# A change to a kernel

A Trainium2 kernel in Tile. Each change is traced through the code before it is run; then its result is given, and at the end why.

## The inputs

From the reference program:

~~~python
D_MODEL = 1024
BATCH = 1
SEQ = 512
DEPTH = 1
N_MEM = 256
BLOCK = 128
FOX_HEADS = 8
FOX_HD = 64
SWA_HEADS = 8
SWA_KV_HEADS = 2
SWA_HD = 64
WINDOW = 128
MEM_HEADS = 4
MEM_HD = 128
N_BRANCH = 3
PEER_HEADS = 8
N_KEYS = 128
N_EXPERTS = N_KEYS * N_KEYS
PEER_QD = 256
PEER_TOPK = 16
PEER_CHUNK = 128
EPS = 1e-6
NEG_INF = -1e30
FOX_W = FOX_HEADS * FOX_HD
SWA_W = SWA_HEADS * SWA_HD
SWA_KV_W = SWA_KV_HEADS * SWA_HD
MEM_W = MEM_HEADS * MEM_HD
IN_WIDTHS = (FOX_W, FOX_W, FOX_W, FOX_HEADS, SWA_W, SWA_KV_W, SWA_KV_W, MEM_W, N_BRANCH * D_MODEL)
IN_COLS = 3 * FOX_W + FOX_HEADS + SWA_W + 2 * SWA_KV_W + MEM_W + N_BRANCH * D_MODEL
kernel_name = 'hybrid_fox_swa_mem_peer_block'
_drawn_inputs = setup_inputs
def setup_inputs(seed: int = 0) -> dict:
    key = jax.random.key(seed)
    ks = jax.random.split(key, 25)
    L = DEPTH
    D = D_MODEL
    def nrm(k, shape, scale):
        return scale * jax.random.normal(k, shape, jnp.float32)
    return {
        'x': nrm(ks[0], (BATCH, SEQ, D), 1.0),
        'mem': nrm(ks[1], (BATCH, N_MEM, D), 1.0),
        'norm1_g': 1.0 + nrm(ks[2], (L, D), 0.02),
        'w_in': nrm(ks[3], (L, D, IN_COLS), D ** -0.5),
        'b_gate': nrm(ks[4], (L, N_BRANCH * D), 0.02),
        'b_forget': 2.0 + nrm(ks[5], (L, FOX_HEADS), 0.5),
        'fox_q_g': 1.0 + nrm(ks[6], (L, FOX_HD), 0.02),
        'fox_k_g': 1.0 + nrm(ks[7], (L, FOX_HD), 0.02),
        'swa_q_g': 1.0 + nrm(ks[8], (L, SWA_HD), 0.02),
        'swa_k_g': 1.0 + nrm(ks[9], (L, SWA_HD), 0.02),
        'swa_sinks': nrm(ks[10], (L, SWA_HEADS), 0.5),
        'mem_norm_g': 1.0 + nrm(ks[11], (L, D), 0.02),
        'w_mem_kv': nrm(ks[12], (L, D, 2 * MEM_W), D ** -0.5),
        'mem_q_g': 1.0 + nrm(ks[13], (L, MEM_HD), 0.02),
        'mem_k_g': 1.0 + nrm(ks[14], (L, MEM_HD), 0.02),
        'w_fox_o': nrm(ks[15], (L, FOX_W, D), FOX_W ** -0.5),
        'w_swa_o': nrm(ks[16], (L, SWA_W, D), SWA_W ** -0.5),
        'w_mem_o': nrm(ks[17], (L, MEM_W, D), MEM_W ** -0.5),
        'w_out': nrm(ks[18], (L, D, D), D ** -0.5),
        'norm2_g': 1.0 + nrm(ks[19], (L, D), 0.02),
        'w_peer_q': nrm(ks[20], (L, D, PEER_HEADS * PEER_QD), D ** -0.5),
        'peer_keys1': nrm(ks[21], (L, PEER_HEADS, N_KEYS, PEER_QD // 2), (PEER_QD // 2) ** -0.5),
        'peer_keys2': nrm(ks[22], (L, PEER_HEADS, N_KEYS, PEER_QD // 2), (PEER_QD // 2) ** -0.5),
        'peer_u': nrm(ks[23], (L, N_EXPERTS, D), D ** -0.5),
        'peer_v': nrm(ks[24], (L, N_EXPERTS, D), (PEER_HEADS * PEER_TOPK) ** -0.5),
    }
def setup_inputs(seed=0):
    import zlib
    import numpy as np
    out = dict(_drawn_inputs(seed))
    spreads = {}
    factors = {'norm1_g': 6.286,
     'b_gate': 8.0,
     'fox_q_g': 8.0,
     'fox_k_g': 8.0,
     'swa_q_g': 8.0,
     'swa_k_g': 8.0,
     'swa_sinks': 105.589,
     'mem_norm_g': 8.0,
     'mem_q_g': 8.0,
     'mem_k_g': 8.0,
     'norm2_g': 47.834}
    for name, (base, spread) in spreads.items():
        noise = np.random.default_rng([zlib.crc32(name.encode()), seed]).standard_normal(out[name].shape)
        drawn = base * np.exp(spread * noise) if base else spread * noise
        out[name] = jnp.asarray(drawn.astype(out[name].dtype))
    for name, factor in factors.items():
        out[name] = (out[name] * factor).astype(out[name].dtype)
    return out
~~~

## The kernel

This version passes the check below. Parts that the changes do not touch are left out, as marked.

~~~python
from contextlib import ExitStack
import concourse.bass as bass
import concourse.tile as tile
from concourse import mybir
from concourse._compat import with_exitstack
F32 = mybir.dt.float32
F32R = mybir.dt.float32r
BF16 = mybir.dt.bfloat16
I32 = mybir.dt.int32
U32 = mybir.dt.uint32
AF = mybir.ActivationFunctionType
OP = mybir.AluOpType
AX = mybir.AxisListType
S, D, NB, KC = 512, 1024, 4, 8
NMEM = 256
EPS = 1e-6
TOPK = 16
PH = 8
NK = 128
NJ = PH * TOPK
NC = 64
GROUPS = ((0,), (1, 2, 3))
BIG = 3
DENSE = (2, 3)
ND = len(DENSE)
TD = 128 * ND
FIRST_U, COVER, DURING, AFTER = 8, 24, 25, 0
KEPT = FIRST_U + COVER
SPILT = (128 - KEPT) // 2
AMONG, UNWEIGHED = 1.0, 14
LAG = FIRST_U + COVER + DURING + AFTER
GA_LATE = 6
URING = 6
VFAR = 3
PLAIN_ROWS, V_EARLY = 12, 5
GQ_AT, GQ_PARTS = 1, 4
RAW_MORE = 5
STEPS_U = 4
SPARE, STEPS_N = 4, 0.8
AHD = 3
GSPLIT = 4
GT = 4
TG = 16
GK = 8
WSLOT = 4 * 264
AHEAD, ROWS_IN, MORE = 4, 5, 2
LATER = 400
PACE = {"search": 9.0, "choose": 8.0, "rows": 3.5}
EARLY_ROWS, PER_ROW = 176, 4.6
@with_exitstack
def tile_block(ctx: ExitStack, tc: tile.TileContext, t: dict, out: bass.AP):
    nc = tc.nc
    V, A, PE, G = nc.vector, nc.scalar, nc.tensor, nc.gpsimd
    consts = ctx.enter_context(tc.tile_pool(name="consts", bufs=1))
    big = ctx.enter_context(tc.tile_pool(name="big", bufs=1))
    small = ctx.enter_context(tc.tile_pool(name="small", bufs=4))
    psum = ctx.enter_context(tc.tile_pool(name="psum", bufs=2, space=bass.MemoryType.PSUM))
    dram = ctx.enter_context(tc.tile_pool(name="dram", bufs=1, space=bass.MemoryType.DRAM))
    wp = ctx.enter_context(tc.tile_pool(name="wp", bufs=3))
    ep = ctx.enter_context(tc.tile_pool(name="ep", bufs=1, side="right"))
    BANKS = {"mm": 2, "tg": 1, "tp": 2, "sc": 2, "acc": 1}
    def bank(tag):
        return psum.tile([128, 512], F32, tag=tag, name=tag, bufs=BANKS[tag])
    side, credit, inside, pace = [iter(())], [0.0], [False], ["search"]
    def pump(part=1.0):
        if inside[0]:
            return
        inside[0] = True
        credit[0] += part * PACE[pace[0]]
        while credit[0] > 0:
            if pace[0] == "search":
                cost = next(side[0], None)
            else:
                with tc.high_priority(-LATER):
                    cost = next(side[0], None)
            if cost is None:
                credit[0] = 0.0
                break
            credit[0] -= cost
        inside[0] = False
    due, share = [0.0], [0.0]
    early, loads = [], [0]
    def load_raw(src, n):
        loads[0] += 1
        pool = early[0] if early and loads[0] % (RAW_MORE + 3) >= 3 else wp
        raw = pool.tile([128, WSLOT], F32, tag="raw", name="raw")
        fill(raw, src, n)
        return raw
    def fill(raw, src, n):
        if len(src.shape) == 3:
            nc.sync.dma_start(raw[:, :n].rearrange("p (c w) -> p c w", c=src.shape[0]), src.rearrange("c p w -> p c w"))
        else:
            nc.sync.dma_start(raw[:, :n], src)
    def load(src, n, w, fetch=None):
        pump()
        raw = (fetch or load_raw)(src, n * w)
        hi = wp.tile([128, WSLOT], F32R, tag="whi", name="whi")
        A.copy(hi[:, :n * w], raw[:, :n * w])
        return raw[:, :n * w], hi[:, :n * w], n, src.shape[0] if len(src.shape) == 3 else 1
    def rest(loaded, pool):
        raw, hi, n, c = loaded
        w = raw.shape[1]
        lo = wp.tile([128, WSLOT], F32R, tag="wlo", name="wlo")[:, :w]
        due[0] += pool
        if due[0] >= 1.0:
            due[0] -= 1.0
            G.tensor_tensor(lo, raw, hi.bitcast(F32), op=OP.subtract)
        else:
            V.tensor_sub(lo, raw, hi.bitcast(F32))
        if c > 1:
            return [x.rearrange("p (c n w) -> p n c w", c=c, n=n) for x in (hi, lo)]
        return [x.rearrange("p (n w) -> p n w", n=n) for x in (hi, lo)]
    def load_split(src, n, w, pool=None, fetch=None):
        return rest(load(src, n, w, fetch), share[0] if pool is None else pool)
    def split(hi, lo, src):
        A.copy(hi, src)
        V.tensor_sub(lo, src, hi.bitcast(F32))
    def mm3(ps, l, r, first=True, last=True):
        (lh, ll), (rh, rl) = l, r
        PE.matmul(ps, lh, rh, start=first, stop=False)
        PE.matmul(ps, lh, rl, start=False, stop=False)
        PE.matmul(ps, ll, rh, start=False, stop=last)
    def small_f(n, tag, bufs=None):
        return small.tile([128, n], F32, tag=tag, name=tag, **({"bufs": bufs} if bufs else {}))
    def wide(tag, nb, dt=F32):
        slot = big.tile([128, (1 if tag == "mg0" else BIG) * D], dt, tag=tag, name=tag)
        return slot[:, :nb * D]
    def by_token(x):
        return x.rearrange("p (b d) -> p b d", d=D)
    def by_k(x):
        return x.rearrange("p (k s) -> p k s", k=KC)
    def chunks(x):
        return [x[:, k] for k in range(x.shape[1])]
    def pair(nb):
        return [by_k(wide(tag, nb, F32R)) for tag in ("hhi", "hlo")]
    xg = by_token(wide("mg0", 1))
    cst = consts.tile([128, 5, 128], F32, name="cst")
    for hf in range(2):
# ... lines 139 to 141 left out
    gcol = consts.tile([128, 46], F32, name="gcol")
    nc.sync.dma_start(gcol, t["g_cols"])
    g1, g2, gm = gcol[:, 0:8], gcol[:, 8:16], gcol[:, 16:24]
    g_fq, g_fk, g_sq, g_sk, g_mq, g_mk = (gcol[:, 24 + i:25 + i] for i in range(6))
    eps = consts.tile([128, 24], F32, name="eps")
    V.memset(eps, EPS)
    mhalf = consts.tile([128, 24], F32, name="mhalf")
    V.memset(mhalf, -0.5)
    def rsqrt_mean(ss, n, size):
        v = small.tile([128, 24], F32, tag="rsv", name="rsv")[:, :n]
        y = small.tile([128, 24], F32, tag="rsy", name="rsy")[:, :n]
        V.scalar_tensor_tensor(v, ss, 1.0 / size, eps[:, :n], op0=OP.mult, op1=OP.add)
        G.tensor_tensor(y, v, mhalf[:, :n], op=OP.pow)
        return y
    def squares(x, dst):
        junk = big.tile([128, D], BF16, tag="junk", name="junk")
        A.activation(junk[:, :x.shape[1]], x, AF.Square, accum_out=dst)
    def new_sums(parts):
        return small.tile([128, BIG, 4], F32, tag="sums", name="sums", bufs=2)[:, :, :parts]
    def factors(sums, nb):
        ss = small_f(BIG, "rss", 2)[:, :nb]
        V.reduce_sum(ss, sums[:, :nb], axis=AX.X)
        return rsqrt_mean(ss, nb, D)
    def diagonals(r, nb):
        dg = small.tile([128, BIG, 128], F32, tag="dg", name="dg", bufs=1)
        for b in range(nb):
            A.activation(dg[:, b], ident, AF.Copy, scale=r[:, b:b + 1])
        return dg
    def turn(xs, g, hi, lo, dg=None, tags=("tp", "sc")):
        w = 128 * len(xs)
        for dc in range(KC):
            ps = bank(tags[dc % len(tags)])
            for b, x in enumerate(xs):
                dst, src = ps[:, b * 128:(b + 1) * 128], x[:, dc * 128:(dc + 1) * 128]
                if dg is None:
                    PE.transpose(dst, src, ident)
                else:
                    PE.matmul(dst, src, dg[:, b], start=True, stop=True)
            A.activation(hi[dc], ps[:, :w], AF.Copy, scale=g[:, dc:dc + 1])
            if lo:
                V.scalar_tensor_tensor(lo[dc], ps[:, :w], g[:, dc:dc + 1], hi[dc].bitcast(F32),
                                       op0=OP.mult, op1=OP.subtract)
    def norm_t(xs, sums, g, hi, lo, tags=("tp", "sc")):
        turn(xs, g, hi, lo, diagonals(factors(sums, len(xs)), len(xs)), tags)
    xsum = new_sums(2)
    for hf in range(2):
        squares(xg[:, 0, hf * 512:(hf + 1) * 512], xsum[:, 0, hf:hf + 1])
    first_w = [load_raw(t["w_skvf"][half], 4 * 264) for half in range(2)]
    nc.sync.dma_start(cst[:, 1:], t["c_mats"][:, 1:])
    pre = ExitStack()
    pp = pre.enter_context(tc.tile_pool(name="pp", bufs=2))
    hT = [chunks(by_k(x)) for x in (ep.tile([128, D], F32R, tag="own", name="own"),
                                    pp.tile([128, D], F32R, name="ownlo", bufs=1))]
    norm_t([xg[:, 0]], xsum, g1, *hT)
    identb = consts.tile([128, 128], BF16, name="identb")
    V.tensor_copy(identb, ident)
    hb = consts.tile([128, 24], F32, name="hb")
    nc.sync.dma_start(hb, t["b_gate_cols"])
    hbh = consts.tile([128, 24], F32, name="hbh")
# ... lines 201 to 204 left out
    grow = consts.tile([128, 16], F32, name="grow")
    rows = t["g_rows"]
    nc.sync.dma_start(grow, bass.AP(tensor=rows.tensor, offset=rows.offset, ap=[[0, 128], [1, 16]]))
    b_forget, sinks = grow[:, 0:8], grow[:, 8:16]
    causb = consts.tile([128, 128], BF16, name="causb")
    V.tensor_copy(causb, caus)
    nsink = consts.tile([128, 8], F32, name="nsink")
    V.tensor_scalar(nsink, sinks, -1.0, None, op0=OP.mult)
    distb = pp.tile([128, 256], BF16, name="distb", bufs=1)
    slope = pp.tile([128, 8, 128], BF16, name="slope", bufs=1)
    raw = wp.tile([128, WSLOT], F32, tag="raw", name="raw")
    nc.sync.dma_start(raw[:, :256], t["c_dist"])
    V.tensor_copy(distb, raw[:, :256])
    for h in range(8):
        A.mul(slope[:, h], ident, 2.0 ** -(h + 1))
    def gemm_nat(lhs, src, n, nb, use, more=None, fetch=None):
        w = [load_split(src[half], 4, n, fetch=fetch) for half in range(2)]
        for b in range(nb):
            ps = bank("mm")[:, :n]
            tok = slice(b * 128, (b + 1) * 128)
            for dc in range(KC):
                wh, wl = (x[:, dc % 4] for x in w[dc // 4])
                mm3(ps, (lhs[0][dc][:, tok], lhs[1][dc][:, tok]), (wh, wl), dc == 0, dc == KC - 1 and not more)
            if more:
                PE.matmul(ps, ones, more, start=False, stop=True)
            use(b, ps)
    def gemm_plain(lhs, src, n, use, fetch):
        ps = bank("mm")[:, :n]
        for half in range(2):
            pump()
            raw = fetch(src[half], 4 * n)
            if len(src[half].shape) == 3:
                w = raw[:, :4 * n].rearrange("p (c k w) -> p k c w", c=src[half].shape[0], k=4)
            else:
                w = raw[:, :4 * n].rearrange("p (k w) -> p k w", k=4)
            for k in range(4):
                dc = 4 * half + k
                PE.matmul(ps, lhs[dc], w[:, k], start=dc == 0, stop=dc == KC - 1)
        use(0, ps)
    def halves(two):
        return two[:, :, :512], two[:, :, 512:]
    def gemm_tr(h, src):
        w = load_split(src, 8, 128)
        ps = bank("mm")[:, :h[0][0].shape[1]]
        for dc in range(KC):
            mm3(ps, (w[0][:, dc], w[1][:, dc]), (h[0][dc], h[1][dc]), dc == 0, dc == KC - 1)
        return ps
    def heads(lhs, src, nb, nh, hd, pad=0, n=None, also=None, fetch=None):
        z = pp.tile([128, BIG, 4 * 66], F32, tag="qn", name="qn")
        z = z[:, :nb, :nh * (hd + pad)].rearrange("p b (h d) -> p b h d", h=nh)
        ss = small_f(BIG * 4, "hss")[:, :nb * nh]
        def use(b, ps):
            A.copy(z[:, b, :, :hd], ps[:, :nh * hd].rearrange("p (h d) -> p h d", h=nh))
            sq = pp.tile([128, 256], F32, tag="sq", name="sq")[:, :nh * hd]
            A.square(sq, ps[:, :nh * hd])
            V.reduce_sum(ss[:, b * nh:b * nh + nh], sq.rearrange("p (h d) -> p h d", h=nh), axis=AX.X)
            if also:
                also(b, ps)
        gemm_nat(lhs, src, n or nh * hd, nb, use, fetch=fetch)
        r = rsqrt_mean(ss, nb * nh, hd)
        for b in range(nb):
            if nb < BIG:
                V.tensor_mul(z[:, b, :, :hd], z[:, b, :, :hd],
                             r[:, b * nh:b * nh + nh, None].to_broadcast([128, nh, hd]))
                continue
            for h in range(nh):
                A.activation(z[:, b, h, :hd], z[:, b, h, :hd], AF.Copy, scale=r[:, b * nh + h:b * nh + h + 1])
        return z
    def tr_heads(dst, qn, g, pieces):
        nb = qn.shape[1]
        w = 128 * nb
        per = 512 // w
        for n, i0 in enumerate(range(0, len(pieces), per)):
            ps = bank(("tg", "tp")[n % 2])
            some = pieces[i0:i0 + per]
            k = some[0](0).shape[1]
            for i, f in enumerate(some):
                for b in range(nb):
                    PE.transpose(ps[:k, i * w + b * 128:i * w + (b + 1) * 128], f(b), ident)
            A.activation(dst[:k, i0:i0 + len(some)], ps[:k, :len(some) * w].rearrange("p (i s) -> p i s", s=w),
                         AF.Copy, scale=g[:k])
    def p_t(p, tiles):
        ps = bank("tp")
        for i in range(tiles):
            PE.transpose(ps[:, i * 128:(i + 1) * 128], p[:, i * 128:(i + 1) * 128], ident)
        pT = pp.tile([128, 512], F32, tag="pT", name="pT")
        A.copy(pT[:, :tiles * 128], ps[:, :tiles * 128])
        return pT
    def new_p():
        return pp.tile([128, 512], F32, tag="p", name="p")
    def new_oT(g):
        return tuple(pp.tile([128, 4, BIG * 128], F32R, tag=n, name=n, bufs=1)[:, :, :128 * len(GROUPS[g])]
                     for n in ("ohi", "olo"))
    def finish(oT, po, den, nh, hd, i0, lb):
        w = nh * hd
        V.reciprocal(den, den)
        o = pp.tile([128, 512], F32, tag="o", name="o", bufs=1)
        V.tensor_mul(o[:, :w].rearrange("p (h d) -> p h d", h=nh), po[:, :w].rearrange("p (h d) -> p h d", h=nh),
                     den[:, :, None].to_broadcast([128, nh, hd]))
        ps = bank("tp")
        for i in range(w // 128):
            PE.transpose(ps[:, i * 128:(i + 1) * 128], o[:, i * 128:(i + 1) * 128], ident)
        dst = slice(i0, i0 + w // 128), slice(lb * 128, (lb + 1) * 128)
        split(oT[0][:, dst[0], dst[1]], oT[1][:, dst[0], dst[1]], ps[:, :w].rearrange("p (u t) -> p u t", t=128))
    sv = pp.tile([128, NB, 128], F32, name="sv", bufs=1)
    skT = pp.tile([128, 1, S], F32, name="skT", bufs=1)
    xf = consts.tile([128, NB, 8], F32, name="xf")
    cum = consts.tile([128, NB, 8], F32, name="cum")
    def skvf(g, hT):
        bl = GROUPS[g]
        nb = len(bl)
        bs = slice(bl[0], bl[0] + nb)
        def also(b, ps):
            A.copy(sv[:, bl[b]], ps[:, 128:256])
            V.tensor_add(xf[:, bl[b]], ps[:, 256:264], b_forget)
        skn = heads(hT, t["w_skvf"], nb, 2, 64, n=264, also=also, fetch=(lambda src, n: first_w.pop(0)) if g == 0 else None)
        tr_heads(skT[:, :, bl[0] * 128:(bl[0] + nb) * 128], skn, g_sk,
                 [lambda b: skn[:, b].rearrange("p h d -> p (h d)")])
        ab = small.tile([128, BIG, 8], F32, tag="ab", name="ab", bufs=2)[:, :nb]
        A.activation(ab, xf[:, bs], AF.Abs)
        A.activation(ab, ab, AF.Exp, scale=-1.0)
        A.activation(ab, ab, AF.Ln, bias=1.0)
        V.scalar_tensor_tensor(xf[:, bs], xf[:, bs], 0.0, ab, op0=OP.min, op1=OP.subtract)
        ps = bank("tg")
        for i, b in enumerate(bl):
            for j in range(b):
                PE.matmul(ps[:, i * 8:i * 8 + 8], ones, xf[:, j], start=j == 0, stop=False)
            PE.matmul(ps[:, i * 8:i * 8 + 8], tri, xf[:, b], start=b == 0, stop=True)
        V.tensor_copy(cum[:, bs].rearrange("p b h -> p (b h)"), ps[:, :nb * 8])
    def memory():
        mx = by_token(wide("mg1", 2))
        for b in range(2):
            nc.sync.dma_start(mx[:, b], t["mem"][b * 128:(b + 1) * 128])
        mT = [chunks(big.tile([128, BIG * D], F32R, tag=tag, name="mT")[:, :KC * NMEM].rearrange(
# ... lines 339 to 348 left out
    mkT = pp.tile([128, 4, NMEM], F32, name="mkT", bufs=1)
    mv = pp.tile([128, 2, 512], F32, name="mv", bufs=1)
    fkT, fv = {}, {}
    def new_q(g):
        return pp.tile([128, 4, BIG * 128], F32, tag="qT", name="qT", bufs=1)[:, :, :128 * len(GROUPS[g])]
    def fox_qkv(g, c, hT):
# ... lines 355 to 357 left out
        if g == 0:
            fkT[c] = pp.tile([128, 4, S], F32, tag="kT", name="kT")
            fv[c] = pp.tile([128, NB, 256], F32, tag="v", name="v")
# ... lines 361 to 390 left out
    def window_q(g, hT):
        qT = new_q(g)
        qs = [heads(hT, t["w_nat"][6 + c], len(GROUPS[g]), 4, 64) for c in range(2)]
        for c, qn in enumerate(qs):
            tr_heads(qT[:, 2 * c:2 * c + 2], qn, g_sq,
                     [lambda b, i=i: qn[:, b, 2 * i:2 * i + 2, :].rearrange("p h d -> p (h d)") for i in range(2)])
        return qT
# ... lines 398 to 427 left out
    def memory_q(g, hT):
        qT = new_q(g)
        qs = [heads(hT, t["w_nat"][8 + c], len(GROUPS[g]), 2, 128) for c in range(2)]
        for c, qn in enumerate(qs):
            tr_heads(qT[:, 2 * c:2 * c + 2], qn, g_mq, [lambda b, h=h: qn[:, b, h, :] for h in range(2)])
        return qT
# ... lines 434 to 454 left out
    def new_g(w):
        return pp.tile([128, BIG * 128], F32, tag="g", name="g", bufs=KC)[:, :w]
    def gates(g, i, hT, ccs=range(4)):
        gs = []
        for cc in ccs:
            c0 = 8 * i + 2 * cc
            if len(GROUPS[g]) == 1:
                bias = pp.tile([128, 256], F32, tag="sq", name="bias")
# ... lines 463 to 474 left out
        def gated(dst, g, ps):
            if i == 0:
                V.scalar_tensor_tensor(dst, g, 1.0, ps, op0=OP.add, op1=OP.mult)
            else:
                V.scalar_tensor_tensor(g, g, 1.0, ps, op0=OP.add, op1=OP.mult)
                V.tensor_add(dst, dst, g)
# ... lines 481 to 495 left out
    def mixers(g, hT):
# ... lines 497 to 520 left out
        mT = [by_k(ep.tile([128, D], F32, tag="own", name="own"))] if nb == 1 else pair(nb)
        if nb == 1:
            for q in range(2):
                ps = bank("tp")
                for i in range(4):
                    PE.transpose(ps[:, i * 128:(i + 1) * 128], merged[:, (4 * q + i) * 128:(4 * q + i + 1) * 128], ident)
                ps, dst = ps.rearrange("p (k s) -> p k s", k=4), slice(4 * q, 4 * q + 4)
                A.activation(mT[0][:, dst], ps, AF.Copy, scale=0.5)
        else:
            for ct, src in enumerate(chunks(by_k(merged))):
                A.activation(mT[0][:, ct], src, AF.Copy, scale=0.5)
                V.scalar_tensor_tensor(mT[1][:, ct], src, 0.5, mT[0][:, ct].bitcast(F32),
                                       op0=OP.mult, op1=OP.subtract)
        mT = [chunks(x) for x in mT]
        x1, sums = by_token(wide(f"mg{g}", nb)), new_sums(4)
        for c in range(4):
            xs = [new_g(256) for _ in range(nb)]
            cols = slice(c * 256, c * 256 + 256)
            for lb, b in enumerate(GROUPS[g]):
                nc.sync.dma_start(xs[lb], t["x"][b * 128:(b + 1) * 128, cols])
            def use(b, ps):
                V.tensor_add(x1[:, b, cols], xs[b], ps)
                squares(x1[:, b, cols], sums[:, b, c:c + 1])
            if nb == 1:
                gemm_plain(mT[0], t["w_out"][c], 256, use, load_raw)
            else:
                gemm_nat(mT, t["w_out"][c], 256, nb, use)
        return x1, sums
    x1, gate, acts, eidx, chosen, h2n = {}, {}, {}, {}, {}, {}
    rstd = ep.tile([128, NB], F32, name="rstd")
    for b in (0, 1):
        eidx[b] = ep.tile([128, NJ], I32, name=f"eidx{b}")
        acts[b] = ep.tile([128, NJ], F32, name=f"acts{b}")
    gates_of = [ep.tile([128, len(bl), TOPK, PH], F32, name=f"gate{g}") for g, bl in enumerate(GROUPS)]
    for g, bl in enumerate(GROUPS):
        for i, b in enumerate(bl):
            gate[b] = gates_of[g][:, i].rearrange("p s h -> p (s h)")
            if b in DENSE:
                chosen[b] = [ep.tile([128, NJ], F32, name=f"e{i}_{b}") for i in (1, 2)]
    class Found:
        def __init__(self, pool, nb):
            self.ids = [pool.tile([128, nb, PH, TOPK], U32, name=f"ids{i}") for i in range(2)]
            self.best = pool.tile([128, nb, PH, TOPK], F32, name="best")
            self.pos = pool.tile([128, nb, PH, TOPK], U32, name="pos")
    ROWS = ((0, 1, 16, 0), (1, 3, 8, 16), (4, 4, 4, 40), (8, 8, 1, 56))
    def search(qq, h2T, f, nb, fetch=None):
        def top16(v, i, src, n):
            tmp = qq.tile([128, 128], F32, tag="tmp", name="tmp")
            V.max(v[:, 0:8], src)
            V.max_index(i[:, 0:8], v[:, 0:8], src)
            V.match_replace(tmp[:, :n], v[:, 0:8], src, -3.0e38)
            V.max(v[:, 8:16], tmp[:, :n])
            V.max_index(i[:, 8:16], v[:, 8:16], tmp[:, :n])
        pairs = {}
        def candidates(v12):
            cand = qq.tile([128, nb, NC], F32, tag="cand", name="cand")
            for i0, ni, nj, c0 in ROWS:
                G.tensor_tensor(cand[:, :, c0:c0 + ni * nj].rearrange("p b (i j) -> p b i j", j=nj),
                                v12[:, :, 0, i0:i0 + ni, None].to_broadcast([128, nb, ni, nj]),
                                v12[:, :, 1, None, :nj].to_broadcast([128, nb, ni, nj]), op=OP.add)
            return cand
        def top_pairs(h):
            if h not in pairs:
                return
            cand = pairs.pop(h)
            for b in range(nb):
                top16(f.best[:, b, h], f.pos[:, b, h], cand[:, b], NC)
                yield 1.2
        def scores(h):
            s = []
            keys = qq.tile([128, 2, NK], F32, tag="keys", name="keys")
            nc.sync.dma_start(keys, t["keysT"][:, 2 * h:2 * h + 2])
            qp = qq.tile([128, 2, 128 * nb], F32, tag="qp", name="qp")
            if nb == 1:
                q = qq.tile([128, 256], F32, tag="q", name="q")
                gemm_plain(h2T, halves(t["w_pq"][2 * h:2 * h + 2]), 256, lambda b, ps: A.copy(q, ps), fetch)
                ps = bank("tg")
                for half in range(2):
                    PE.transpose(ps[:, half * 128:(half + 1) * 128], q[:, half * 128:(half + 1) * 128], ident)
                A.copy(qp.rearrange("p i s -> p (i s)"), ps[:, :256])
            else:
                for half in range(2):
                    A.copy(qp[:, half], gemm_tr(h2T, t["w_pq"][2 * h + half]))
            for half in range(2):
                ps = bank("sc")
                for b in range(nb):
                    PE.matmul(ps[:, b * 128:(b + 1) * 128], qp[:, half, b * 128:(b + 1) * 128], keys[:, half],
                              start=True, stop=True)
                sc = qq.tile([128, nb, NK], F32, tag="s", name="s", bufs=2 * (deep + 1))
                A.copy(sc.rearrange("p b k -> p (b k)"), ps[:, :128 * nb])
                s.append(sc)
            return s
        deep = 1 if nb == 1 else 2
        ready = [scores(h) for h in range(deep)]
        for h in range(PH):
            s = ready.pop(0)
            if h + deep < PH:
                ready.append(scores(h + deep))
            v12 = qq.tile([128, nb, 2, TOPK], F32, tag="v12", name="v12")
            for b in range(nb):
                for half in range(2):
                    top16(v12[:, b, half], f.ids[half][:, b, h], s[half][:, b], NK)
                    yield 1.6
            yield from top_pairs(h - 1)
            pairs[h] = candidates(v12)
        yield from top_pairs(PH - 1)
    def weigh(pool, f, g):
        nb = len(GROUPS[g])
        ex = pool.tile([128, nb, PH, TOPK], F32, name="ex")
        V.tensor_sub(ex, f.best, f.best[:, :, :, 0:1].to_broadcast([128, nb, PH, TOPK]))
        for b in range(nb):
            bf = ex[:, b].rearrange("p h s -> p (h s)")
            A.activation(bf, bf, AF.Exp, scale=rstd[:, GROUPS[g][b]:GROUPS[g][b] + 1])
        yield 0.4
        den = small.tile([128, BIG * PH], F32, tag="gden", name="gden", bufs=1)[:, :nb * PH]
        dv = den.rearrange("p (b h) -> p b h", b=nb)
        V.reduce_sum(dv, ex, axis=AX.X)
# ... lines 638 to 642 left out
    def iota_of(pool):
        x = pool.tile([128, TOPK * NJ // 2], F32, name="iota_k")
        nc.sync.dma_start(x, t["c_iota_k"])
        return x.bitcast(BF16).rearrange("p (k s) -> p k s", k=TOPK)
    def choose(bp, f, lb, iota_k, dst):
        def new(tag, dt=F32):
            return bp.tile([128, PH, TOPK], dt, tag=tag, name=tag)
        sh, p3, p2, ri, rj = new("sh", U32), new("p3"), new("p2"), new("ri"), new("rj")
        V.tensor_scalar(sh, f.pos[:, lb], 3, None, op0=OP.logical_shift_right)
        V.tensor_scalar(p3, sh, -1.0, 0.0, op0=OP.add, op1=OP.max)
        V.tensor_scalar(sh, f.pos[:, lb], 2, None, op0=OP.logical_shift_right)
        V.tensor_copy(p2, f.pos[:, lb])
        yield 0.6
        V.scalar_tensor_tensor(p3, sh, -6.0, p3, op0=OP.add, op1=OP.max)
        V.scalar_tensor_tensor(ri, p2, -48.0, p3, op0=OP.add, op1=OP.max)
        yield 0.4
        V.tensor_scalar(rj, ri, 4.0, 24.0, op0=OP.mult, op1=OP.add)
        V.tensor_scalar(p3, ri, 8.0, 8.0, op0=OP.mult, op1=OP.add)
        V.scalar_tensor_tensor(rj, ri, 16.0, rj, op0=OP.mult, op1=OP.min)
        yield 0.6
        V.scalar_tensor_tensor(rj, ri, 48.0, rj, op0=OP.add, op1=OP.min)
        V.tensor_tensor(rj, rj, p3, op=OP.min)
        V.tensor_sub(rj, p2, rj)
        for i, r in enumerate((ri, rj)):
            yield 0.6
            rb = bp.tile([128, TOPK, PH], BF16, tag="rb", name="rb")
            V.tensor_copy(rb, r.rearrange("p h s -> p s h"))
            idb = bp.tile([128, TOPK, PH], BF16, tag="idb", name="idb")
            V.tensor_copy(idb, f.ids[i][:, lb].rearrange("p h k -> p k h"))
            hot = bp.tile([128, TOPK, TOPK, PH], BF16, tag="hot", name="hot")
            hv = hot.rearrange("p k s h -> p k (s h)")
            V.tensor_tensor(hv, rb.rearrange("p s h -> p (s h)")[:, None, :].to_broadcast([128, TOPK, NJ]),
                            iota_k, op=OP.is_equal)
            yield 1.6
            V.tensor_tensor(hot, hot, idb[:, :, None, :].to_broadcast([128, TOPK, TOPK, PH]), op=OP.mult)
            yield 1.4
            for n in (8, 4, 2):
                V.tensor_add(hv[:, :n], hv[:, :n], hv[:, n:2 * n])
            V.tensor_add(dst[i], hv[:, 0], hv[:, 1])
            yield 1.4
    def numbers_of(pool, f, lb, b, iota_k):
        g2r = pool.tile([128, D], F32, name="g2r")
        row = t["g2_row"]
        nc.sync.dma_start(g2r, bass.AP(tensor=row.tensor, offset=row.offset, ap=[[0, 128], [1, D]]))
        e = [pool.tile([128, NJ], F32, tag=f"e{i}", name=f"e{i}") for i in range(2)]
        yield from choose(pool, f, lb, iota_k, e)
        V.scalar_tensor_tensor(e[0], e[0], float(NK), e[1], op0=OP.mult, op1=OP.add)
        V.tensor_copy(eidx[b], e[0])
        if b == 0:
            h2n[0] = h2n[1] = ep.tile([128, D], F32, tag="own", name="own")
        V.scalar_tensor_tensor(h2n[b], x1[b], rstd[:, b:b + 1], g2r, op0=OP.mult, op1=OP.mult)
        yield 1.3
    JOBS = [(b, tab, j) for b in (0, 1) for tab in "uv" for j in range(NJ)]
    known, issued, done, ahead, flying, rpool = [2 * NJ], [0], [0], [AHEAD], {}, []
    def step(apart=False):
        while issued[0] < min(known[0], done[0] + ahead[0] + 1):
            n = issued[0]
            issued[0] += 1
            b, tab, j = JOBS[n]
            if ahead[0] > AHEAD and n % (ROWS_IN + MORE) >= ROWS_IN:
                r = wp.tile([128, WSLOT], F32, tag="raw", name="row")[:, :D]
            else:
                r = rpool[0].tile([128, D], F32, tag="row", name="row", bufs=ROWS_IN)
            G.indirect_dma_start(out=r, out_offset=None, in_=t["peer_" + tab],
                                 in_offset=bass.IndirectOffsetOnAxis(ap=eidx[b][:, j:j + 1], axis=0))
            flying[n] = r
        n = done[0]
        done[0] += 1
        b, tab, j = JOBS[n]
        r, c = flying.pop(n), slice(j, j + 1)
        if tab == "u":
            scr = big.tile([128, D], BF16, tag="junk", name="scr")
            tc.keep_in_program_order(
                V.scalar_tensor_tensor(scr, r, 1.0, h2n[b], op0=OP.mult, op1=OP.mult, accum_out=acts[b][:, c]))
            if j == NJ - 1:
                A.activation(acts[b], acts[b], AF.Gelu)
                V.tensor_mul(acts[b], acts[b], gate[b])
        elif apart:
            A.activation(r, r, AF.Copy, scale=acts[b][:, c])
            G.tensor_tensor(x1[b], x1[b], r, op=OP.add)
        else:
            tc.keep_in_program_order(
                V.scalar_tensor_tensor(x1[b], r, acts[b][:, c], x1[b], op0=OP.mult, op1=OP.add))
    def beside():
        kept = ExitStack()
        f = Found(kept.enter_context(tc.tile_pool(name="ia", bufs=1, side="right")), 1)
        with tc.tile_pool(name="qa", bufs=2, side="right") as qq:
            h2T = chunks(qq.tile([128, KC, 128], F32, name="aT", bufs=1))
            turn([x1[0]], g2, h2T, None)
            V.tensor_copy(rstd[:, 0:1], factors(sums, 1))
            yield 0.0
            lent, turns = by_token(wide("mg1", BIG)), [0]
            def fetch(src, n):
                i = turns[0] % (BIG + 1)
                turns[0] += 1
                raw = lent[:, i] if i < BIG else qq.tile([128, D], F32, tag="raw", name="raw", bufs=1)
                fill(raw, src, n)
                return raw
            yield from search(qq, h2T, f, 1, fetch)
        pace[0] = "choose"
        share[0] = 0.0
        with tc.tile_pool(name="ca", bufs=1, side="right") as pool:
            iota_k = iota_of(pool)
            yield from weigh(pool, f, 0)
            yield from numbers_of(pool, f, 0, 0, iota_k)
        kept.close()
        pace[0], share[0] = "rows", 0.0
        credit[0] += 20.0
        rpool.append(ctx.enter_context(tc.tile_pool(name="rows", bufs=1, side="right")))
        while done[0] < EARLY_ROWS:
            step()
            yield 1.4
    later = []
    def get_x():
        xg, xsum = by_token(wide("mg1", BIG)), new_sums(1)
        for lb, b in enumerate(GROUPS[1]):
            nc.sync.dma_start(xg[:, lb], t["x"][b * 128:(b + 1) * 128])
            squares(xg[:, lb], xsum[:, lb])
        hT = [chunks(x) for x in pair(BIG)]
        norm_t([xg[:, b] for b in range(BIG)], xsum, g1, *hT)
        later.append(hT)
    with tc.tile_pool(name="ra", bufs=RAW_MORE, side="right") as ra:
        early.append(ra)
        xb, sums = mixers(0, hT)
        early.pop()
    x1[0] = xb[:, 0]
    hT, = later
    side[0] = beside()
    next(side[0])
    share[0] = 0.5
    xb, sums = mixers(1, hT)
    side[0] = iter(())
    for lb, b in enumerate(GROUPS[1]):
        x1[b] = xb[:, lb]
    pre.close()
    dp = ctx.enter_context(tc.tile_pool(name="dp", bufs=2))
    build = ExitStack()
    found = build.enter_context(tc.tile_pool(name="ib", bufs=1))
    gq, acc, late, v_raw, u_raw = {}, {}, [], {}, {}
    soon = dp.tile([128, LAG + 1 - GA_LATE, TD], F32, name="ga", bufs=1)
    def ga(k):
        s = k % (LAG + 1)
        return soon[:, s] if s <= LAG - GA_LATE else late[0][:, s - (LAG + 1 - GA_LATE)]
    def fetch_u(k):
        if not FIRST_U <= k < NK:
            return
        s = (k - FIRST_U) % URING
        if s % BIG == 0 or not u_ring[s // BIG]:
            if k - FIRST_U < URING:
                u_ring[s // BIG] = by_token(wide(("hhi", "hlo")[s // BIG], BIG))
        u_raw[k] = u_ring[s // BIG][:, s % BIG]
        nc.sync.dma_start(u_raw[k], t["uT"][k])
    u_ring, u_next = [None, None], [FIRST_U]
    def fetch_u_to(k):
        while u_next[0] <= min(k, NK - 1):
            fetch_u(u_next[0])
            u_next[0] += 1
    def dense_u(k):
        if k < FIRST_U:
            w = load_raw(t["uT"][k], D)[:, :D]
        else:
            fetch_u_to(k + URING - 1)
            w = u_raw.pop(k)
        w = w.rearrange("p (n w) -> p n w", n=KC)
        yield
        ps = bank("mm")
        for dc in range(KC):
            PE.matmul(ps[:, :TD], w[:, dc], h2f[dc], start=dc == 0, stop=dc == KC - 1)
            yield
        A.activation(ga(k), ps[:, :TD], AF.Gelu)
    f = Found(found, BIG)
    h2T = [chunks(x) for x in pair(BIG)]
    h2f = chunks(dp.tile([128, KC, TD], F32, name="h2f", bufs=1))
    k_u, share[0] = 0, 0.0
    with tc.tile_pool(name="qb", bufs=2) as qq:
        turn([x1[b] for b in GROUPS[1]], g2, *h2T)
        spent, dg, credit[0] = 0.0, None, 0.0
        for cost in search(qq, h2T, f, BIG):
            spent += cost
            if dg is None and spent > 12.0:
                V.tensor_copy(rstd[:, 1:NB], factors(sums, BIG))
                dg = diagonals(rstd[:, 2:NB], ND)
                turn([x1[b] for b in DENSE], g2, h2f, None, dg)
            credit[0] += cost
            while credit[0] >= PER_ROW and NJ <= done[0] < known[0]:
                credit[0] -= PER_ROW
                with tc.high_priority(-LATER):
                    step(apart=True)
            if k_u < FIRST_U and spent > 104.0 / FIRST_U * (k_u + 1):
                list(dense_u(k_u))
                k_u += 1
    assert k_u == FIRST_U, (k_u, spent)
    cp = build.enter_context(tc.tile_pool(name="cp", bufs=1))
    ctx.enter_context(tc.manual_schedule(engines={mybir.EngineType.Pool, mybir.EngineType.DVE, mybir.EngineType.PE}))
    gd = [dram.tile([128, 128 // TG, NK * TG], F32, name=f"gd{i}") for i in range(ND)]
    slots, sides, stage = {}, {}, {}
    numbers = bank("tg")[:, :NK]
    V.tensor_copy(numbers, iota)
    iota_k = iota_of(cp)
    def turn_block(i):
        ps = bank("acc")
        b = DENSE[i]
        for k, src in enumerate((*chosen[b], gate[b])):
            PE.transpose(ps[:, k * 128:(k + 1) * 128], src, ident)
        eT = sp.tile([128, 3, 128], F32, tag="eT", name="eT", bufs=2)
        A.copy(eT.rearrange("p a b -> p (a b)"), ps[:, :384])
        slots[i] = eT
    def tokens(n):
        i, q = divmod(n, 128 // GT)
        return i, q * GT, slice(q * GT, (q + 1) * GT)
    def build_sides(n):
        i, _, ts = tokens(n)
        eT = slots[i]
        o = sp.tile([128, 2, GT, NK], F32, tag="o", name="o", bufs=AHD + 1)
        V.tensor_tensor(o, numbers[:, None, None, :].to_broadcast([128, 2, GT, NK]),
                        eT[:, :2, ts, None].to_broadcast([128, 2, GT, NK]), op=OP.is_equal)
        for u in range(GT):
            A.activation(o[:, 0, u], o[:, 0, u], AF.Copy, scale=eT[:, 2, ts.start + u:ts.start + u + 1])
        sides[n] = o
    def spread(n):
        i, t0, _ = tokens(n)
        o = sides.pop(n)
        if t0 % TG == 0:
            stage[0] = [wp.tile([128, WSLOT], F32, tag=tag, name="st")[:, :SPILT * TG].rearrange(
                "p (k t) -> p k t", t=TG) for tag in ("whi", "wlo")]
        ps = bank(("sc", "tp")[n % 2]).rearrange("p (t k) -> p t k", t=4)
        for u in range(GT):
            PE.matmul(ps[:, u], o[:, 1, u], o[:, 0, u], start=True, stop=True)
        c = t0 % TG
        kept = soon[:, :KEPT, i * 128 + t0:i * 128 + t0 + GT]
        V.tensor_mul(kept, ps[:, :, :KEPT].rearrange("p t k -> p k t"), kept)
        for hf in range(2):
            k0 = KEPT + hf * SPILT
            A.copy(stage[0][hf][:, :, c:c + GT], ps[:, :, k0:k0 + SPILT].rearrange("p t k -> p k t"))
        if c + GT == TG:
            for hf in range(2):
# ... lines 879 to 881 left out
    def get_gates(k, part):
        k -= k % GK
        if not KEPT <= k < NK or not 0 <= part < GQ_PARTS:
            return
        if part == 0:
            gq["raw"] = gp[0].tile([128, ND, 128 // TG, GK * TG], F32, tag="gq", name="gq")
            gq[k] = gq["raw"].rearrange("p i g (k t) -> p (i g) k t", k=GK)
        n = ND * (128 // TG) // GQ_PARTS
        i, g = divmod(part * n, 128 // TG)
        nc.sync.dma_start(gq["raw"][:, i, g:g + n], gd[i][:, g:g + n, k * TG:(k + GK) * TG])
    def fetch_v(k):
        if k < NK:
            pool, n = (gp[0], 1) if k % SPARE == SPARE - 1 else (wp, None)
            tag = "last" if n else "raw"
            raw = pool.tile([128, D if n else WSLOT], F32, tag=tag, name=tag, **({"bufs": n} if n else {}))
            v_raw[k] = raw[:, :D]
            nc.sync.dma_start(v_raw[k], t["peer_v"][k * NK:(k + 1) * NK])
    def operands(k):
        fetch_v(k + VFAR)
        get_gates(k + GK, k % GK - GQ_AT)
        raw, a = v_raw.pop(k), ga(k)
# ... lines 903 to 906 left out
        ah = gp[0].tile([128, TD], F32R, tag="ah", name="ah")
        al = gp[0].tile([128, TD], F32R, tag="al", name="al")
        A.copy(ah, a)
        hi = wp.tile([128, WSLOT], F32R, tag="whi", name="whi")[:, :D]
        A.copy(hi, raw)
        w = [x[:, 0] for x in rest((raw, hi, 1, 1), 0.0)]
        V.tensor_sub(al, a, ah.bitcast(F32))
        return w, ah, al
    def dense_v(k, w, ah, al):
        if k == 0:
            tags = ["tp", "tp", "sc", "sc"]
            for i in range(ND):
                for hf in range(2):
                    acc[i, hf] = bank(tags.pop())
        for i in range(ND):
            tok = slice(i * 128, i * 128 + 128)
            for hf in range(2):
                d = slice(hf * 512, hf * 512 + 512)
                mm3(acc[i, hf], (ah[:, tok], al[:, tok]), (w[0][:, d], w[1][:, d]), k == 0, k == NK - 1)
    NBAT = ND * 128 // GT
    PER = 128 // GT
# ... lines 928 to 933 left out
    credit[0] = 0.0
    for job in (*(choose(cp, f, lb, iota_k, chosen[DENSE[lb - 1]]) for lb in (1, 2)), numbers_of(cp, f, 0, 1, iota_k)):
        for cost in job:
# ... lines 937 to 940 left out
    known[0] = len(JOBS)
    build.close()
    lp = ctx.enter_context(tc.tile_pool(name="late", bufs=1))
    late.append(lp.tile([128, GA_LATE, TD], F32, name="late"))
    spreading = ExitStack()
    sp = spreading.enter_context(tc.tile_pool(name="sp", bufs=1))
# ... lines 947 to 950 left out
    credit[0] = 0.0
# ... lines 952 to 977 left out
    gp = [ctx.enter_context(tc.tile_pool(name="gp", bufs=2))]
# ... lines 979 to 997 left out
def _layout(i):
    import numpy as np
    i = {k: np.ascontiguousarray(v) for k, v in i.items()}
    f = np.float32
    def chunks(w, width):
        k, n = w.shape
        return np.ascontiguousarray(
            w.reshape(k // 128, 128, n // width, width).transpose(2, 1, 0, 3)).reshape(n // width, 128, -1)
    def halves(w, width):
        return np.stack([chunks(w[:512], width), chunks(w[512:], width)], axis=1)
# ... lines 1008 to 1032 left out
    def col(v, n):
        return np.concatenate([v] * n + [np.ones(128 - n * len(v), f)])[:, None]
# ... lines 1035 to 1049 left out
    def words(v):
        half = (v.astype(f).view(np.uint32) >> 16).astype(np.uint16)
        return np.tile(half.view(f)[None], (128, 1))
# ... lines 1053 to 1055 left out
def kernel(**inputs):
# ... lines 1057 to 1061 left out
    for name, a in _layout(inputs).items():
        arrays[f"in_{name}_dram"] = a
        aps[name] = nc.dram_tensor(f"in_{name}_dram", a.shape, mybir.dt.from_np(a.dtype), kind="ExternalInput").ap()
    res = nc.dram_tensor("out_0_dram", (S, D), F32, kind="ExternalOutput").ap()
# ... lines 1066 to 1070 left out
~~~

## The check

Each version is built for the chip and then run in the instruction-level simulator with its race detector on. The run must end, and the outputs must be finite and agree with the reference within bounds. A version can fail by a data race, a semaphore race, a deadlock, NaN or inf, wrong values, a read of memory that it has not written, or a refusal by the build. The simulator fills memory that was never written with NaN and refuses most reads of bytes that still belong to an earlier tile. Tile gives a tile its slot at its first write; tiles of one tag take their slots in the order in which the code first writes them, while other ready work may be reordered; a deadlock over slots is found when the kernel is built. The race detector takes semaphore waits and drains, with what follows from them, as order. Queue order serves between TensorE's matmuls and transposes, except in the row-tile case below; on another engine it does not order a compute instruction's write after an earlier compute instruction's read, whatever the distance. It also counts as data races, when nothing orders them, two engines on one PSUM bank and 32-partition quadrant, reads included; two matmuls from different row tiles of one tiling mode into one bank and quadrant; and two Pool instructions in which different Q7 cores both read or both write the same 16 partitions, the cores being counted from each operand's start partition. A wait on an engine's compute instruction covers its earlier compute instructions. Most reads of SBUF or PSUM bytes last written under another tensor's name are refused, padding included.

## Change 1, to the kernel above

~~~diff
--- before.py
+++ after.py
@@ -46,7 +46,7 @@
 AHEAD, ROWS_IN, MORE = 4, 5, 2
 LATER = 400
 PACE = {"search": 9.0, "choose": 8.0, "rows": 3.5}
-EARLY_ROWS, PER_ROW = 176, 4.6
+EARLY_ROWS, PER_ROW, PER_SUM = 176, 4.4, 6.2
 @with_exitstack
 def tile_block(ctx: ExitStack, tc: tile.TileContext, t: dict, out: bass.AP):
     nc = tc.nc
@@ -248,6 +248,13 @@
         ps = bank("mm")[:, :h[0][0].shape[1]]
         for dc in range(KC):
             mm3(ps, (w[0][:, dc], w[1][:, dc]), (h[0][dc], h[1][dc]), dc == 0, dc == KC - 1)
+        return ps
+    def plain_tr(h, src, fetch):
+        pump()
+        w = fetch(src, D)[:, :D].rearrange("p (n w) -> p n w", n=KC)
+        ps = bank("mm")[:, :h[0].shape[1]]
+        for dc in range(KC):
+            PE.matmul(ps, w[:, dc], h[dc], start=dc == 0, stop=dc == KC - 1)
         return ps
     def heads(lhs, src, nb, nh, hd, pad=0, n=None, also=None, fetch=None):
         z = pp.tile([128, BIG, 4 * 66], F32, tag="qn", name="qn")
@@ -600,7 +607,7 @@
                 A.copy(qp.rearrange("p i s -> p (i s)"), ps[:, :256])
             else:
                 for half in range(2):
-                    A.copy(qp[:, half], gemm_tr(h2T, t["w_pq"][2 * h + half]))
+                    A.copy(qp[:, half], plain_tr(h2T, t["w_pq"][2 * h + half], fetch))
             for half in range(2):
                 ps = bank("sc")
                 for b in range(nb):
@@ -688,8 +695,7 @@
         yield from choose(pool, f, lb, iota_k, e)
         V.scalar_tensor_tensor(e[0], e[0], float(NK), e[1], op0=OP.mult, op1=OP.add)
         V.tensor_copy(eidx[b], e[0])
-        if b == 0:
-            h2n[0] = h2n[1] = ep.tile([128, D], F32, tag="own", name="own")
+        h2n[b] = ep.tile([128, D], F32, tag="own", name="own")
         V.scalar_tensor_tensor(h2n[b], x1[b], rstd[:, b:b + 1], g2r, op0=OP.mult, op1=OP.mult)
         yield 1.3
     JOBS = [(b, tab, j) for b in (0, 1) for tab in "uv" for j in range(NJ)]
@@ -718,8 +724,12 @@
                 A.activation(acts[b], acts[b], AF.Gelu)
                 V.tensor_mul(acts[b], acts[b], gate[b])
         elif apart:
-            A.activation(r, r, AF.Copy, scale=acts[b][:, c])
-            G.tensor_tensor(x1[b], x1[b], r, op=OP.add)
+            if not summed:
+                summed.append(ep.tile([128, D], F32, tag="own", name="own"))
+                A.activation(summed[0], r, AF.Copy, scale=acts[b][:, c])
+            else:
+                A.activation(r, r, AF.Copy, scale=acts[b][:, c])
+                G.tensor_tensor(summed[0], summed[0], r, op=OP.add)
         else:
             tc.keep_in_program_order(
                 V.scalar_tensor_tensor(x1[b], r, acts[b][:, c], x1[b], op0=OP.mult, op1=OP.add))
@@ -752,7 +762,7 @@
         while done[0] < EARLY_ROWS:
             step()
             yield 1.4
-    later = []
+    later, summed = [], []
     def get_x():
         xg, xsum = by_token(wide("mg1", BIG)), new_sums(1)
         for lb, b in enumerate(GROUPS[1]):
@@ -811,13 +821,19 @@
             yield
         A.activation(ga(k), ps[:, :TD], AF.Gelu)
     f = Found(found, BIG)
-    h2T = [chunks(x) for x in pair(BIG)]
+    h2T = chunks(by_k(wide("hhi", BIG)))
     h2f = chunks(dp.tile([128, KC, TD], F32, name="h2f", bufs=1))
     k_u, share[0] = 0, 0.0
     with tc.tile_pool(name="qb", bufs=2) as qq:
-        turn([x1[b] for b in GROUPS[1]], g2, *h2T)
-        spent, dg, credit[0] = 0.0, None, 0.0
-        for cost in search(qq, h2T, f, BIG):
+        turn([x1[b] for b in GROUPS[1]], g2, h2T, None)
+        turns = [0]
+        def fetch(src, n):
+            turns[0] += 1
+            raw = wp.tile([128, WSLOT], F32, tag=("whi", "wlo")[turns[0] % 2], name="raw")
+            fill(raw, src, n)
+            return raw
+        spent, dg, credit[0], sums_due = 0.0, None, 0.0, 0.0
+        for cost in search(qq, h2T, f, BIG, fetch):
             spent += cost
             if dg is None and spent > 12.0:
                 V.tensor_copy(rstd[:, 1:NB], factors(sums, BIG))
@@ -827,11 +843,18 @@
             while credit[0] >= PER_ROW and NJ <= done[0] < known[0]:
                 credit[0] -= PER_ROW
                 with tc.high_priority(-LATER):
+                    step()
+            sums_due += cost
+            while sums_due >= PER_SUM and NJ <= done[0] < known[0]:
+                sums_due -= PER_SUM
+                with tc.high_priority(-LATER):
                     step(apart=True)
             if k_u < FIRST_U and spent > 104.0 / FIRST_U * (k_u + 1):
                 list(dense_u(k_u))
                 k_u += 1
     assert k_u == FIRST_U, (k_u, spent)
+    if summed:
+        V.tensor_add(x1[0], x1[0], summed[0])
     cp = build.enter_context(tc.tile_pool(name="cp", bufs=1))
     ctx.enter_context(tc.manual_schedule(engines={mybir.EngineType.Pool, mybir.EngineType.DVE, mybir.EngineType.PE}))
     gd = [dram.tile([128, 128 // TG, NK * TG], F32, name=f"gd{i}") for i in range(ND)]
~~~

### Trace

1. The hunks in order.
- Constants: `PER_ROW` goes 4.6 to 4.4, and `PER_SUM = 6.2` is new.
- `plain_tr`: one fetch and eight F32 matmuls into bank "mm".
- `scores`: the branch for nb = 3 calls `plain_tr` in place of `gemm_tr`.
- `numbers_of`: `h2n[b]` is its own tile of `ep` tag "own" for each b.
- `step(apart=True)`: sums into `summed[0]`, also tag "own", instead of `x1[b]`.
- `later, summed = [], []`.
- Group 1 search: `h2T` takes only "hhi", as F32. A new `fetch` uses `wp` tags "whi" and "wlo". `sums_due` is new.
- Loop: plain `step()` on `credit`, `step(apart=True)` on `sums_due`.
- After the search: `V.tensor_add(x1[0], x1[0], summed[0])`.

2. Shapes in `plain_tr`. `halves` slices `w_pq[2h:2h+2]` as `two[:, :, :512]` and `two[:, :, 512:]`, and the old `load_split(src, 8, 128)` moved 1024 columns. So `t["w_pq"][i]` is [128, 1024] with a 2-D shape, and `fill` takes its second arm: `nc.sync.dma_start(raw[:, :n], src)` with n = 1024. `WSLOT` is 1056, so it fits. The read `[:, :D]` covers exactly the 1024 columns written, so no padding is read. The view is [128, 8, 128] and `w[:, dc]` is [128, 128].

3. The moving operand. `wide("hhi", BIG)` is [128, 3072] F32, `by_k` gives [128, 8, 384], and `chunks` gives eight [128, 384] pieces. `h[0].shape[1]` is 384, so the output is 1536 bytes, within a 2 KiB bank. Stationary and moving operands are both F32, as in `dense_u`. `start=dc == 0` clears and `stop=dc == 7` ends; only one group is open in that bank. Could two groups share an "mm" bank? Each `bank("mm")` is a separate tile, and `list(dense_u(k_u))` runs a whole group at once. The Trainium skill's PSUM page limits one matmul output to one bank, which holds.

4. Who writes `h2T`? `turn(..., g2, h2T, None)` writes `hi[dc]` for dc = 0..7 by `A.activation(hi[dc], ps[:, :w], ...)` with w = 384. With `lo` None the Vector arm is skipped. All eight are written before `scores(0)`. The `.bitcast(F32)` on `hi[dc]` sits in the skipped arm.

5. Is "hlo" missed? `u_ring` takes `wide("hhi")` and `wide("hlo")` afresh for k ≥ 8, while the search runs only `dense_u` for k < 8, which uses `load_raw`. In the "hhi" order of first writes, mixers' pair comes before `h2T`, and `h2T` before `u_ring[0]`; each earlier one has its last reader earlier in the code. "hlo" has one tile fewer. No cycle.

6. The `fetch` slots. `turns` goes 1, 2, 3, ..., tags wlo, whi, wlo, ..., three slots each. `scores(0)` and `scores(1)` make four fetches, and later heads two each, sixteen in total. Each tile is read by eight matmuls that wait only on the DMA, `h2T` and an "mm" bank. The "mm" banks are emptied by `A.copy(qp[:, half], ...)` or the Gelu. The seventh fetch waits for the first tile's matmuls, which come earlier. Nothing else printed in this loop takes whi or wlo: `rest` and `load` are no longer called, and the rows use `rpool` or tag "raw". No slot cycle.

7. Names. `fetch` and `turns` become locals of `tile_block`; `beside` has its own, and the other functions take `fetch` as a parameter. `summed` is assigned before any `step` executes, since `beside` first advances at `next(side[0])`, below `later, summed`.

8. Tag "own", one slot. Tiles: the first hT high part, mT of group 0, `h2n[0]`, `summed[0]`, `h2n[1]`. Last readers of `h2n[0]` are the u rows, jobs 0 to 127. `EARLY_ROWS` = 176 puts those before the search, and the loop's own guard `NJ <= done[0]` refuses any apart step before job 128. So `summed[0]` can take the slot once job 127 is finished.

9. The first apart step: `A.activation(summed[0], r, AF.Copy, scale=acts[b][:, c])` writes all 1024 columns, so no accumulator byte is unwritten. Middle trips scale `r` in place and `G.tensor_tensor(summed[0], summed[0], r)`. Both are SBUF and start at partition 0, so each Q7 core keeps its own 16 partitions. The GPSIMD page's warning concerns different cores; it does not bite here, and Tile orders the dependent pair.

10. Loop by hand. One head costs 6 × 1.6 + 3 × 1.2 = 13.2; eight give 105.6. `sums_due` reaches 6.2 seventeen times (105.4). `credit` is set to 0.0 by `pump` in `plain_tr`, as `side[0]` is empty; `load` had the same call. Plain steps are thus at most 24. From 176 the count ends at no more than 217, below `known[0]` = 256. All apart steps therefore have b = 0, so adding `summed[0]` to `x1[0]` alone is right. `k_u` needs `spent` above 104, and 105.6 meets it; the assert holds.

11. Can the mixed adders lose a row? Every job pops its own `flying` entry and goes either to `x1[0]` on Vector or to `summed[0]`. The split is additive and the final add joins them. `x1[0]` now has only Vector writers in this loop. Its earlier readers, the `turn` and `h2n[0]` among them, precede in the code and are tracked.

12. Row slots: `ROWS_IN` = 5, and `issued` runs at most five beyond the row being consumed. DMA n+5 takes any freed slot of the tag; all rows up to n have their consumers, Vector, ACT or Pool, written earlier, so one comes free. The Pool adds wait only for ACT and earlier Pool work. No consumer depends on a later DMA, even with the Vector rows at lowered priority.

13. Does `h2n[1]` deadlock on the slot? `V.tensor_add(x1[0], x1[0], summed[0])` is the last printed reader of `summed[0]` and is written before `numbers_of(cp, f, 0, 1, iota_k)` runs its body. That write of `h2n[1]` waits for an add that depends only on earlier work. `known[0] = len(JOBS)` comes after, so rows of b = 1 read `h2n[1]` once written.

14. Could an omitted line call `step(apart=True)` after the join? Its sum would be lost. The lines at 928 to 933, 937 to 940, 947 to 950, 952 to 977 and 979 to 997 are among those left out; no printed line does so, and no guess is made. The remaining b = 0 rows, 39 or more, are taken there, and plain `step()` adds them to `x1[0]` after the join.

15. Numerics: the query projection moves from three float32r products to a plain F32 product, already used in `gemm_plain` for group 0. The summing order of 17 rows changes only rounding. Space: no new tag or larger tile; `h2T` shrinks.

16. Weighing. No printed line gives a fault. The riskiest new access is `summed[0]` sharing the single "own" slot between `h2n[0]` and `h2n[1]`. It is closed by `NJ <= done[0]` before it and by `V.tensor_add(x1[0], x1[0], summed[0])` after it. The residual risk is an apart step in omitted lines, which could show as wrong values. The forecast is a pass.

Verdict before the run: it passes the check (chance of passing: 86 in 100).

### Result

The version passed the check.

## Why change 1 passed

A near version deadlocked:

~~~text
DeadlockException: Deadlock detected!
Tile own_8074 (needed by I-8075, InstActivation from kernel.py::730) is waiting for a slot of tag 'own' (without tag= or offset=, a tile's tag is its name) of pool 'ep' (bufs=1); all of that tag's slots are held by own_3109.
Tile row_8330 (needed by I-8333, InstDMACopy from kernel.py::713) is waiting for a slot of tag 'row' (without tag= or offset=, a tile's tag is its name) of pool 'rows' (bufs=5); all of that tag's slots are held by row_7048, row_7091, row_8088, row_8204, row_8268.
If the tiles on a line above must be live at the same time, raise bufs= for their tag or give some of them another tag.
[cut]
~~~

From that version to this one:

~~~diff
--- before.py
+++ after.py
@@ -696,6 +696,5 @@
         V.scalar_tensor_tensor(e[0], e[0], float(NK), e[1], op0=OP.mult, op1=OP.add)
         V.tensor_copy(eidx[b], e[0])
-        if b == 0:
-            h2n[0] = h2n[1] = ep.tile([128, D], F32, tag="own", name="own")
+        h2n[b] = ep.tile([128, D], F32, tag="own", name="own")
         V.scalar_tensor_tensor(h2n[b], x1[b], rstd[:, b:b + 1], g2r, op0=OP.mult, op1=OP.mult)
         yield 1.3
~~~

The riskiest point is `summed[0]`, which needs the one slot of `ep` tag "own". Here each b has its own tile: `h2n[b] = ep.tile([128, D], F32, tag="own", name="own")`. The last readers of `h2n[0]` are the u rows, jobs 0 to 127, and `NJ <= done[0]` keeps the first apart step behind them. The slot is therefore free for `A.activation(summed[0], ...)`. `V.tensor_add(x1[0], x1[0], summed[0])` ends that use before `h2n[1]` is first written.

The near version had `h2n[0] = h2n[1] = ep.tile(...)` under `if b == 0`. That one tile stays live until the b = 1 u rows, which are written after the apart steps. The message says `own_8074`, needed by an InstActivation, waits while `own_3109` holds the slot. By the diff's line numbers, line 730 of that version is `A.activation(summed[0], r, AF.Copy, scale=acts[b][:, c])`, and the repair changes only the shared tile, so the pair is `summed[0]` and that tile. `row_8330` waits too, with five row tiles held; likely some wait on the blocked sum, so the b = 1 rows that would free `own_3109` never load.

The deciding rule comes from the message and the stated check: a tile keeps its slot until its last accessor, and tiles of one tag take slots in code order. Before this change the shared tile was harmless, because the apart step added into `x1[b]` and no other "own" tile came between its uses.

On a chip. No chip run of this version is shown, and a pass in the simulator leaves that open.

The trace in hindsight. The forecast was right. Steps 8 and 13 decided it: five tiles in turn on one "own" slot, with `summed[0]` between `h2n[0]` and `h2n[1]`. The counts recompute: 13.2 per head, 105.6 in all, at most 17 apart and 24 plain steps, 217 rows from 176, and 39 left of 256. Step 14 rested on left-out lines; the pass settles for the simulator that no harmful apart step follows the join. Step 15 names the plain F32 query products without measuring their error; the pass settles that it is within the check's bounds.

To carry over. When a new tile is put on a tag with one slot, list every tile of that tag in first-write order and check that each one's last accessor is written before the next one's first write; a tile aliased under two names lives until its last accessor under either name.
